# A change to a kernel

A Trainium2 kernel in Tile. Each change is traced through the code before it is run; then its result is given, and at the end why.

## The inputs

From the reference program:

~~~python
D_MODEL = 1024
BATCH = 1
SEQ = 256
DEPTH = 2
HEAD_DIM = 64
N_Q_HEADS = 8
N_KV_HEADS = 2
GQA_GROUP = N_Q_HEADS // N_KV_HEADS
ATTN_WIDTH = N_Q_HEADS * HEAD_DIM
KV_WIDTH = N_KV_HEADS * HEAD_DIM
N_CONV_GROUPS = 8
CONV_WIDTH = N_CONV_GROUPS * HEAD_DIM
MIX_WIDTH = ATTN_WIDTH + CONV_WIDTH
CONV_K = 3
WINDOW = 128
BLOCK = 128
D_FF = 2816
NORM_EPS = 1e-6
Q_END = ATTN_WIDTH
K_END = Q_END + KV_WIDTH
V_END = K_END + KV_WIDTH
CB_END = V_END + CONV_WIDTH
CC_END = CB_END + CONV_WIDTH
CH_END = CC_END + CONV_WIDTH
IN_WIDTH = CH_END
DEPTH_2 = 1
N_META = 16
GRID_W = 64
EPS = 1e-6
MLA_HEADS = 8
MLA_NOPE = 128
MLA_ROPE = 64
MLA_V = 128
MLA_Q_RANK = 256
MLA_KV_RANK = 256
MLA_WIDTH = MLA_HEADS * MLA_V
ROPE_BASE = 10000.0
Q_BLOCK = 128
NA_HEADS = 16
NA_HEAD_DIM = 64
NA_WIDTH = NA_HEADS * NA_HEAD_DIM
NA_WIN_R = 8
NA_WIN_C = 16
D_INNER = MLA_WIDTH + NA_WIDTH
IN_SIZES = (MLA_Q_RANK, MLA_KV_RANK, MLA_ROPE, MLA_WIDTH, NA_WIDTH, NA_WIDTH, NA_WIDTH, NA_WIDTH)
def setup_inputs(seed=0):
    out = dict(first_inputs(seed))
    for name, value in second_inputs(seed + 1).items():
        if name != "x":
            out[name + "_2"] = value
    return out
def setup_inputs(seed=0):
    import zlib
    import numpy as np
    out = dict(_drawn_inputs(seed))
    spreads = {}
    factors = {'attn_sink': 4.513,
     'norm_w_2': 6.012,
     'q_lat_norm_w_2': 8.0,
     'kv_lat_norm_w_2': 8.0,
     'mla_qn_w_2': 8.0,
     'mla_qpe_w_2': 8.0,
     'mla_kn_w_2': 8.0,
     'mla_kpe_w_2': 8.0,
     'na_q_norm_w_2': 8.0,
     'na_k_norm_w_2': 8.0,
     'na_meta_bias_2': 3.65}
    for name, (base, spread) in spreads.items():
        noise = np.random.default_rng([zlib.crc32(name.encode()), seed]).standard_normal(out[name].shape)
        drawn = base * np.exp(spread * noise) if base else spread * noise
        out[name] = jnp.asarray(drawn.astype(out[name].dtype))
    for name, factor in factors.items():
        out[name] = (out[name] * factor).astype(out[name].dtype)
    return out
~~~

## The kernel

This version passes the check below. Parts that the changes do not touch are left out, as marked.

~~~python
import math
from contextlib import ExitStack
import numpy as np
import concourse.bass as bass
import concourse.bacc as bacc
import concourse.tile as tile
from concourse import mybir
from concourse.bass_utils import run_bass_kernel_spmd
from concourse.masks import make_identity
F32 = mybir.dt.float32
F32R = mybir.dt.float32r
U32 = mybir.dt.uint32
AF = mybir.ActivationFunctionType
ALU = mybir.AluOpType
AX = mybir.AxisListType
PSUM = bass.MemoryType.PSUM
DRAM = bass.MemoryType.DRAM
ENG = mybir.EngineType
P = 128
D = 1024
T = 256
NM = 16
TK = T + NM
KT = D // P
DFF = 2816
NG = DFF // 256
NF = DFF // P
DEPTH = 2
NH = 8
EPS = 1e-6
BIG = 1.0e30
NAH = 16
DRN = 7
WARM = 28
G_F1, G_MX, G_F2 = 0, 16, 32
G_FIN, G_N2, G_CONV, G_LAT, G_HEAD = 48, 56, 64, 88, 92
G_ALL = 102
class Weave:
    def __init__(self, most=6):
        self.active, self.queue, self.most = [], [], most
    def add(self, gens):
        self.queue += gens
    def tick(self, start=1):
        for g in list(self.active):
            if next(g, self) is self:
                self.active.remove(g)
        while start and self.queue and len(self.active) < self.most:
            g = self.queue.pop(0)
            next(g)
            self.active.append(g)
            start -= 1
    def drain(self):
        while self.active or self.queue:
            self.tick()
class Kernel:
    def __init__(self, nc, tc, ctx, a):
        self.nc, self.tc, self.ctx, self.a = nc, tc, ctx, a
        pool = lambda name, **kw: ctx.enter_context(tc.tile_pool(name=name, **kw))
        self.cp = pool("cp", bufs=1)
        self.ring = pool("ring", bufs=1)
        self.xp = pool("xp", bufs=1)
        self.wp = pool("wp", bufs=1)
        self.sp = pool("sp", bufs=1)
        self.ps = pool("ps", bufs=1, space=PSUM)
        self.dp = pool("dp", bufs=1, space=DRAM)
        self.n = 0
        self.todo = []
    def nm(self, s):
        self.n += 1
        return f"{s}_{self.n}"
    def chunk(self, dt=F32, w=TK):
        return self.wp.tile([P, w], dt, tag="c", name=self.nm("c"), bufs=51)
    def small(self, w, tag="sm", p=P, bufs=24):
        return self.sp.tile([p, w], F32, tag=tag, name=self.nm(tag), bufs=bufs)
    def pp(self, dt=F32R):
        return self.wp.tile([P, 512], dt, tag="pp", name=self.nm("pp"), bufs=14)
    def ptile(self):
        return self.wp.tile([P, 384], F32, tag="p", name=self.nm("p"), bufs=6)
    def bank(self):
        return self.ps.tile([P, 512], F32, tag="ps", name=self.nm("ps"), bufs=8)
    def unit(self, src, pieces=1):
        nc = self.nc
        raw = self.ring.tile([P, 1024], F32, tag="wr", name=self.nm("wr"), bufs=5)
        h = self.ring.tile([P, 1024], F32R, tag="wh", name=self.nm("wh"), bufs=6)
        l = self.ring.tile([P, 1024], F32R, tag="wl", name=self.nm("wl"), bufs=6)
        n = 1024 // pieces
        for i in range(pieces):
            nc.sync.dma_start(out=raw[:, i * n:(i + 1) * n], in_=src[:, i * n:(i + 1) * n])
        for i in range(pieces):
            self.split(raw[:, i * n:(i + 1) * n], h[:, i * n:(i + 1) * n], l[:, i * n:(i + 1) * n])
        return h, l
    def mm3(self, out, a, b, start, stop, skip=False):
        mm = self.nc.tensor.matmul
        kw = dict(skip_group_check=True) if skip else {}
        mm(out, lhsT=a[0], rhs=b[0], start=start, stop=False, **kw)
        mm(out, lhsT=a[0], rhs=b[1], start=False, stop=False, **kw)
        mm(out, lhsT=a[1], rhs=b[0], start=False, stop=stop, **kw)
    def split(self, src, h, l):
        self.nc.scalar.copy(h, src)
        self.nc.vector.tensor_tensor(out=l, in0=src, in1=h.bitcast(F32), op=ALU.subtract)
    def consts(self):
        nc, cp, a = self.nc, self.cp, self.a
        t = lambda w, name, p=P, dt=F32: cp.tile([p, w] if isinstance(w, int) else [p] + w, dt, name=name)
        self.ident = t(P, "ident")
        make_identity(nc, self.ident)
        self.ones = t(P, "ones")
        nc.vector.memset(self.ones, 1.0)
        self.mhalf = t(4, "mhalf")
        nc.vector.memset(self.mhalf, -0.5)
        nc.scalar.copy(t(4, "act0"), self.mhalf)
        self.gains = t(G_ALL, "gains")
        nc.sync.dma_start(out=self.gains, in_=a["gains"])
    def warm(self, n):
        ps = self.bank()
        for _ in range(n):
            self.nc.tensor.transpose(ps[:, :P], self.ones, self.ident)
    def xT_load(self, q):
        nc = self.nc
        r = self.pp(F32)
        nc.sync.dma_start(out=r, in_=self.a["xT"][q])
        for i in range(2):
            k = 2 * q + i
            g = self.gains[:, G_F1 + k:G_F1 + k + 1]
            src = r[:, i * T:(i + 1) * T]
            nc.scalar.mul(self.xh[k][:, :T], src, g)
            nc.vector.scalar_tensor_tensor(out=self.xl[k][:, :T], in0=src, scalar=g, in1=self.xh[k][:, :T].bitcast(F32),
                                           op0=ALU.mult, op1=ALU.subtract)
    def load_x(self):
        nc = self.nc
        self.x = self.xp.tile([P, 2, D], F32, name="x")
        for t in range(2):
            nc.sync.dma_start(out=self.x[:, t, :], in_=self.a["x"][t])
        self.inv0 = [self.inv_tok(self.x[:, t, :], D) for t in range(2)]
    def late_consts(self):
        nc, cp, a = self.nc, self.cp, self.a
        t = lambda w, name, p=P, dt=F32: cp.tile([p, w] if isinstance(w, int) else [p] + w, dt, name=name)
        self.dist = t(384, "dist")
        nc.sync.dma_start(out=self.dist, in_=a["dist"])
        self.sink = t(DEPTH * NH, "sink")
        nc.sync.dma_start(out=self.sink, in_=a["sink"].partition_broadcast(P))
        self.sink8 = t(DEPTH * NH, "sink8")
        nc.vector.tensor_scalar(out=self.sink8, in0=self.sink, scalar1=8.0, scalar2=None, op0=ALU.mult)
        self.g2 = t(8, "g2")
        nc.vector.tensor_tensor(out=self.g2, in0=self.gains[:, G_FIN:G_FIN + 8], in1=self.gains[:, G_N2:G_N2 + 8], op=ALU.mult)
    def inv_tok(self, src, n, p=P):
        nc = self.nc
        s = self.small(2)
        for i in range(2):
            scr = self.pp(F32)
            nc.scalar.activation(scr[:p], src[:, i * 512:(i + 1) * 512], AF.Square, accum_out=s[:p, i:i + 1])
        nc.vector.tensor_tensor(out=s[:p, 0:1], in0=s[:p, 0:1], in1=s[:p, 1:2], op=ALU.add)
        return self.rs_tok(s[:, 0:1], n, p)
    def rs_tok(self, s, n, p=P):
        nc = self.nc
        m = self.small(1)
        nc.vector.tensor_scalar(out=m[:p], in0=s[:p], scalar1=1.0 / n, scalar2=EPS, op0=ALU.mult, op1=ALU.add)
        inv = self.small(1)
        nc.gpsimd.tensor_tensor(out=inv[:p], in0=m[:p], in1=self.mhalf[:p, :1], op=ALU.pow)
        return inv
    def new_xT(self):
        self.xh = [self.xp.tile([P, TK], F32R, tag=f"xh{k}", name=self.nm("xh")) for k in range(KT)]
        self.xl = [self.xp.tile([P, TK], F32R, tag=f"xl{k}", name=self.nm("xl")) for k in range(KT)]
    def xT_part(self, t, half, gain):
        nc = self.nc
        pss = [self.bank() for _ in range(2)]
        ks = [4 * half + i for i in range(4)]
        at = lambda i: pss[i // 2][:, (i % 2) * P:(i % 2 + 1) * P]
        cs = slice(t * P, (t + 1) * P)
        for i, k in enumerate(ks):
            nc.tensor.transpose(at(i), self.x[:, t, k * P:(k + 1) * P], self.ident)
        for i, k in enumerate(ks):
            nc.scalar.mul(self.xh[k][:, cs], at(i), gain[:, k:k + 1])
        for i, k in enumerate(ks):
            nc.vector.scalar_tensor_tensor(out=self.xl[k][:, cs], in0=at(i), scalar=gain[:, k:k + 1],
                                           in1=self.xh[k][:, cs].bitcast(F32), op0=ALU.mult, op1=ALU.subtract)
    def contract(self, items, finish, tail=4, mid=None):
        acc = {(t, half): self.bank() for half in range(2) for t in range(2)}
        n = len(items)
        got = {}
        def step(i, t, half):
            lh, w = got[i]
            self.mm3(acc[t, half], (lh[0][t], lh[1][t]),
                     (w[0][:, half * 512:half * 512 + 512], w[1][:, half * 512:half * 512 + 512]), i == 0, i == n - 1)
        for i in range(n - tail):
            got[i] = items[i]()
# ... lines 186 to 201 left out
        for half in range(2):
# ... lines 203 to 210 left out
    def flush(self, age=0):
        while self.todo and self.todo[0][0] + 1 >= age:
            self.todo.pop(0)[1]()
        for e in self.todo:
            e[0] += 1
    def residual(self, scale, gain, last=False):
        nc = self.nc
        def finish(t, half, acc):
            xs = self.x[:, t, half * 512:half * 512 + 512]
            if scale == 1.0:
# ... lines 221 to 223 left out
            if last:
                nc.sync.dma_start(out=self.a["out"][t, :, half * 512:half * 512 + 512], in_=xs)
                return
            if (t, half) == (0, 0):
                self.new_xT()
                self.inv = [None, None]
            self.todo.append([0, lambda: after(t, half)])
        def after(t, half):
            self.xT_part(t, half, gain)
            if half == 1:
                self.inv[t] = self.inv_tok(self.x[:, t, :], D)
        return finish
    def ffn(self, gu, wd, gain_next, extra=iter(()), first=False):
# ... lines 237 to 239 left out
        def act(j, banks):
            hs[j] = []
            inv = self.inv0
            for t in range(2):
                s = self.chunk()[:, :256]
                nc.scalar.activation(s, banks[t][:, :256], AF.Silu, scale=inv[t])
                h = self.chunk()[:, :256]
                nc.vector.scalar_tensor_tensor(out=h, in0=banks[t][:, 256:], scalar=inv[t], in1=s, op0=ALU.mult, op1=ALU.mult)
                hs[j].append(h)
        def mid(j):
            tb = self.bank()
            for t in range(2):
                for c in range(2):
                    nc.tensor.transpose(tb[:, c * 256 + t * P:c * 256 + (t + 1) * P], hs[j][t][:, c * P:(c + 1) * P], self.ident)
            hts[j] = self.pp(), self.pp()
            self.split(tb, *hts[j])
        def item(f):
            def get():
                w = self.unit(wd[f])
                o = (f % 2) * 256
                return tuple([x[:, o + t * P:o + (t + 1) * P] for t in range(2)] for x in hts[f // 2]), w
            return get
        down = None
        for j in range(NG):
            banks = [self.bank() for _ in range(2)]
            for q in range(4):
                if first and j == 0:
                    self.xT_load(q)
                u = self.unit(gu[j, q], 2 if first and j == 0 and q < 2 else 1)
                if first and j == 0 and q == 3:
                    self.load_x()
                for t in range(2):
                    for k in (2 * q, 2 * q + 1):
                        o = (k % 2) * 512
                        self.mm3(banks[t], (xh[k][:, t * P:(t + 1) * P], xl[k][:, t * P:(t + 1) * P]),
                                 (u[0][:, o:o + 512], u[1][:, o:o + 512]), k == 0, k == KT - 1)
                if j == 0 and q == 0 and not first:
                    self.flush()
                    self.inv0 = self.inv
                late = first and j == 1
                if late and q == 0:
                    act(0, prev)
                if q == (2 if late else 0) and j > 0:
                    mid(j - 1)
                for _ in range(2 * (q == 3) if late else (q in (1, 2) and 0 < j < NG - 1)):
                    if down is None:
                        down = self.contract([item(f) for f in range(NF)], self.residual(0.5, gain_next), mid=lambda: mid(NG - 1))
                    next(down)
            if first and j == 0:
                prev = banks
            else:
                act(j, banks)
            if j > 1:
                next(extra, None)
                next(extra, None)
        for _ in down:
            pass
    def bcast_inv(self, invs, width):
        nc = self.nc
        ps = self.bank()
        o = 0
        for inv, n in invs:
            dg = self.wp.tile([P, P], F32, tag="dg", name=self.nm("dg"), bufs=2)
            nc.vector.tensor_scalar(out=dg[:n, :n], in0=self.ident[:n, :n], scalar1=inv[:n], scalar2=None, op0=ALU.mult)
            nc.tensor.matmul(ps[:, o:o + n], lhsT=self.ones[:n, :], rhs=dg[:n, :n], start=True, stop=True)
            o += n
        return ps
    def proj_part(self, pr, ks):
        w, ps, n = pr
        for k in ks:
            self.mm3(ps[:, :n], (w[0][:, k * P:(k + 1) * P], w[1][:, k * P:(k + 1) * P]),
                     (self.xh[k][:, :n], self.xl[k][:, :n]), k == 0, k == KT - 1)
        return ps
    def proj(self, src, n):
        return self.proj_part((self.unit(src), self.bank(), n), range(KT))
    def proj_first(self, srcs):
        prs = [(self.unit(src), self.bank(), n) for src, n in srcs]
        for i, pr in enumerate(prs):
            self.proj_part(pr, range(4))
            if i == 1:
                self.flush()
        return [self.proj_part(pr, range(4, KT)) for pr in prs]
    def mixer(self, l, w_in, w_out, gain_next):
        nc = self.nc
        ib, ib2 = self.chunk()[:, :T], self.chunk()[:, :T]
        def scaled_split(ps):
            r = self.chunk()[:, :T]
            nc.vector.tensor_tensor(out=r, in0=ps[:, :T], in1=ib, op=ALU.mult)
            h, lo = self.chunk(F32R)[:, :T], self.chunk(F32R)[:, :T]
            self.split(r, h, lo)
            return h, lo
        cat, q, kv, wv = {}, {}, {}, Weave()
        def values(ps):
            vT = self.chunk()[:, :T]
            nc.vector.tensor_tensor(out=vT, in0=ps[:, :T], in1=ib, op=ALU.mult)
            kv["vT"] = vT
        def values2():
            pv = self.bank()
            for b in range(2):
                nc.tensor.transpose(pv[:, b * P:(b + 1) * P], kv["vT"][:, b * P:(b + 1) * P], self.ident)
            kv["v"] = self.chunk(F32R)[:, :T], self.chunk(F32R)[:, :T]
            self.split(pv[:, :T], *kv["v"])
# ... lines 342 to 407 left out
        def item(c):
            def get():
                w = self.unit(w_out[c])
                h, lo = cat[c]
                return ([h[:, t * P:(t + 1) * P] for t in range(2)], [lo[:, t * P:(t + 1) * P] for t in range(2)]), w
            return get
        p_k, p_q, p_v, p_q1 = self.proj_first([(w_in[c], T) for c in (0, 2, 1, 3)])
        inv = self.inv
        ps = self.bcast_inv([(inv[0], P), (inv[1], P)], T)
# ... lines 417 to 421 left out
        nc.scalar.activation(ib2, ps[:, :T], AF.Square)
        wv.add([soft(0, 0), soft(0, 1), soft(1, 0), soft(1, 1)])
        for c in (2, 3):
            q[c] = scaled_split(self.proj(w_in[2 + c], T))
            wv.add([soft(c, 0), soft(c, 1)])
            wv.tick()
        values2()
        for c in range(4):
            for _ in conv(c):
                wv.tick()
        out = self.contract([item(c) for c in (4, 5, 6, 7, 0, 1, 2, 3)], self.residual(1.0, gain_next))
        for _ in range(4):
            next(out)
            wv.tick()
        wv.drain()
        for _ in out:
            pass
    def rsqrt(self, m, p=P, w=TK):
        nc = self.nc
        y = self.chunk()[:p, :w]
        nc.scalar.activation(y, m, AF.Ln)
        nc.scalar.activation(y, y, AF.Exp, scale=-0.5)
        t = self.chunk()[:p, :w]
        nc.vector.tensor_tensor(out=t, in0=y, in1=y, op=ALU.mult)
        nc.vector.scalar_tensor_tensor(out=t, in0=t, scalar=-0.5, in1=m, op0=ALU.mult, op1=ALU.mult)
        nc.vector.scalar_tensor_tensor(out=y, in0=t, scalar=1.5, in1=y, op0=ALU.add, op1=ALU.mult)
        return y
    def block2_early(self):
        nc, cp, a, sp = self.nc, self.cp, self.a, self.sp
        t = lambda w, name, p=P, dt=F32: cp.tile([p, w] if isinstance(w, int) else [p] + w, dt, name=name)
        self.metaT = t([KT, NM], "metaT")
        nc.sync.dma_start(out=self.metaT, in_=a["metaT"])
        meta = [self.pp(F32) for _ in range(2)]
        s = t(2, "ms")
        for i in range(2):
            nc.sync.dma_start(out=meta[i][:NM], in_=a["meta"][:, i * 512:(i + 1) * 512])
            scr = self.pp(F32)
            nc.scalar.activation(scr[:NM], meta[i][:NM], AF.Square, accum_out=s[:NM, i:i + 1])
        nc.vector.tensor_tensor(out=s[:NM, 0:1], in0=s[:NM, 0:1], in1=s[:NM, 1:2], op=ALU.add)
        m = t(1, "mm")
        nc.vector.tensor_scalar(out=m[:NM], in0=s[:NM, 0:1], scalar1=1.0 / D, scalar2=EPS, op0=ALU.mult, op1=ALU.add)
        self.inv_meta = t(1, "minv")
        nc.gpsimd.tensor_tensor(out=self.inv_meta[:NM], in0=m[:NM], in1=self.mhalf[:NM, :1], op=ALU.pow)
        self.mbias = t(NAH * NM, "mbias")
        nc.sync.dma_start(out=self.mbias, in_=a["meta_bias"].partition_broadcast(P))
    def block2_tables(self):
        self.block2_early()
        yield
        yield from self.block2_consts()
        yield from self.bias_tables()
    def bias_tables(self):
        nc, a = self.nc, self.a
        self.scratch = self.dp.tile([NAH, DRN, 64 * P], F32, name="scratch")
        mask = self.cp.tile([P, P], F32, name="namask")
        nc.sync.dma_start(out=mask, in_=a["namask"])
        src = a["rel_bias"]
        flat = self.scratch.rearrange("(e h) r (q c) -> e q (h r) c", e=2, c=P)
        n = 8 * DRN
        for i in range(0, n, 4):
            tb = self.wp.tile([P, 2, TK], F32, tag="nb", name=self.nm("nb"), bufs=2).rearrange("p b c -> p (b c)")[:, :512]
            for e in range(2):
                sl = bass.AP(tensor=src.tensor, offset=src.offset + (e * n + i) * P, ap=[[0, 64], [1, 4 * P]])
                nc.gpsimd.dma_start(out=tb[64 * e:64 * e + 64], in_=sl)
            t3 = tb.rearrange("p (r c) -> p r c", c=P)
            nc.gpsimd.tensor_tensor(out=t3, in0=t3, in1=mask[:, None, :].to_broadcast([P, 4, P]), op=ALU.add)
            for e in range(2):
                nc.gpsimd.dma_start(out=flat[e][:, i:i + 4], in_=t3[64 * e:64 * e + 64])
            yield
    def block2_consts(self):
        nc, cp, a = self.nc, self.cp, self.a
        t = lambda w, name, p=P, dt=F32: cp.tile([p, w] if isinstance(w, int) else [p] + w, dt, name=name)
        self.cosT = self.chunk()
        nc.sync.dma_start(out=self.cosT, in_=a["cosT"])
        self.sinT = self.chunk()
        nc.sync.dma_start(out=self.sinT, in_=a["sinT"])
        self.perm = t(P, "perm")
        nc.sync.dma_start(out=self.perm, in_=a["perm"])
        self.ind1 = t([8, 16], "ind1")
        nc.sync.dma_start(out=self.ind1, in_=a["ind1"])
        self.ind2 = t([8, 16], "ind2")
        nc.sync.dma_start(out=self.ind2, in_=a["ind2"])
        self.id16 = t(16, "id16", 16, F32R)
        nc.vector.tensor_copy(out=self.id16, in_=self.ident[:16, :16])
        self.bt = t([8, P], "btr", 16, F32R)
        nc.vector.tensor_copy(out=self.bt.rearrange("r c (e p) -> r (c e) p", p=64), in_=self.ident[:16, :16, None].to_broadcast([16, 16, 64]))
        yield
        g = self.gains
        gh = G_HEAD
        self.gk = t(2, "gk")
        nc.vector.tensor_tensor(out=self.gk[:, 0:1], in0=g[:, gh:gh + 1], in1=g[:, gh + 2:gh + 3], op=ALU.mult)
        nc.vector.scalar_tensor_tensor(out=self.gk[:, 1:2], in0=g[:, gh + 6:gh + 7], scalar=0.125, in1=g[:, gh + 7:gh + 8], op0=ALU.mult, op1=ALU.mult)
        self.rope = {}
        for name, gi in (("q", 1), ("k", 3)):
            c = t(TK, "cos" + name)
            s = t(TK, "sin" + name)
            sw = gh + (8 if name == "q" else 9)
            nc.vector.tensor_scalar(out=c, in0=self.cosT, scalar1=g[:, gh + gi:gh + gi + 1], scalar2=None, op0=ALU.mult)
            nc.vector.tensor_scalar(out=s, in0=self.sinT, scalar1=g[:, sw:sw + 1], scalar2=None, op0=ALU.mult)
            self.rope[name] = (c, s)
            yield
    def block2(self, w2, wuq, wukv, wv, wo):
        nc = self.nc
        for k in range(KT):
            h, l = self.xh[k][:, T:TK], self.xl[k][:, T:TK]
            nw = self.gains[:, G_N2 + k:G_N2 + k + 1]
            nc.scalar.mul(h, self.metaT[:, k, :], nw)
            nc.vector.scalar_tensor_tensor(out=l, in0=self.metaT[:, k, :], scalar=nw, in1=h.bitcast(F32), op0=ALU.mult, op1=ALU.subtract)
        tb = self.cp.tile([P, TK], F32, name="totbc")
        et = self.cp.tile([P, TK], F32, name="epst")
        def totals():
            tot = []
            fg = [self.pp(F32) for _ in range(2)]
            for half in range(2):
                nc.sync.dma_start(out=fg[half], in_=self.a["final_norm"][half * 512:half * 512 + 512].partition_broadcast(P))
            for t in range(2):
                for half in range(2):
                    xs = self.x[:, t, half * 512:half * 512 + 512]
                    nc.vector.scalar_tensor_tensor(out=xs, in0=xs, scalar=inv1[t], in1=fg[half], op0=ALU.mult, op1=ALU.mult)
                inv2 = self.inv_tok(self.x[:, t, :], D)
                tt = self.small(1)
                nc.vector.tensor_tensor(out=tt, in0=inv1[t], in1=inv2, op=ALU.mult)
                tot.append(tt)
            return tot
        def raw(ps, n):
            r = self.chunk()[:, :n]
            nc.vector.tensor_tensor(out=r, in0=ps[:, :n], in1=tb[:, :n], op=ALU.mult)
            return r
        def copied(ps, n):
            r = self.chunk()[:, :n]
            nc.scalar.copy(r, ps[:, :n])
            return r
        def lat(pss, n):
            rs, sqs = [], []
            for c in range(2):
                r = copied(pss[c], n)
                s = self.chunk()[:, :n]
                nc.scalar.activation(s, pss[c][:, :n], AF.Square)
                rs.append(r)
                sqs.append(s)
            nc.vector.tensor_tensor(out=sqs[0], in0=sqs[0], in1=sqs[1], op=ALU.add)
            return rs, sqs[0]
        def lat_norm(rs, sq, n, g0):
# ... lines 564 to 569 left out
            for c in range(2):
                g = self.gains[:, g0 + c:g0 + c + 1]
                nc.vector.scalar_tensor_tensor(out=rs[c], in0=rs[c], scalar=g, in1=iv, op0=ALU.mult, op1=ALU.mult)
                h, l = self.chunk(F32R)[:, :n], self.chunk(F32R)[:, :n]
                self.split(rs[c], h, l)
                out.append((h, l))
            return out
        gate = []
        def squared(r, n):
            s = self.chunk()
            nc.scalar.activation(s[:, :n], r, AF.Square)
            if n < TK:
                nc.vector.memset(s[:, n:TK], 1.0)
            return s
        def stats(items, eps=None):
            ps = self.bank()
            for i, (r, n, two, c, s) in enumerate(items):
# ... lines 587 to 596 left out
            def spread(item):
                r, n, two, c, _ = item
                o = self.bank()
                lt = self.bt[:, c, :] if two else self.id16[:, c:c + 1].to_broadcast([16, P])
                nc.tensor.matmul(o[:, :n], lhsT=lt, rhs=h[:, :n], start=True, stop=False)
                nc.tensor.matmul(o[:, :n], lhsT=lt, rhs=l[:, :n], start=False, stop=True)
                return o[:, :n]
            return spread
        def halves(r):
            h, l = self.chunk(F32R)[:, :r.shape[1]], self.chunk(F32R)[:, :r.shape[1]]
            self.split(r, h, l)
            return h, l
        def normed(item, spread, gain=None):
            r = item[0]
            o = spread(item)
            if gain is None:
                nc.vector.tensor_tensor(out=r, in0=o, in1=r, op=ALU.mult)
            else:
                nc.vector.scalar_tensor_tensor(out=r, in0=r, scalar=gain, in1=o, op0=ALU.mult, op1=ALU.mult)
            return halves(r)
        def roped(item, spread, which):
            r, n = item[0], item[1]
            cs, sn = self.rope[which]
            ps = self.bank()
            nc.tensor.matmul(ps[:, :n], lhsT=self.perm, rhs=r, start=True, stop=True)
            t = self.chunk()[:, :n]
            nc.vector.tensor_tensor(out=t, in0=ps[:, :n], in1=sn[:, :n], op=ALU.mult)
            nc.vector.tensor_tensor(out=r, in0=r, in1=cs[:, :n], op=ALU.mult)
            nc.vector.tensor_tensor(out=r, in0=r, in1=t, op=ALU.add)
            o = spread(item)
            nc.vector.tensor_tensor(out=r, in0=o, in1=r, op=ALU.mult)
            return halves(r)
        kts = ((0, P), (P, P), (T, NM))
        kpe = []
        def mla_up(g):
            def up(u, j, x, n):
                ps = self.bank()
                for k in range(2):
                    o = j * 256 + k * P
                    self.mm3(ps[:, :n], (u[0][:, o:o + P], u[1][:, o:o + P]), x[k], k == 0, k == 1)
                r = copied(ps, n)
                return r, n, squared(ps[:, :n], n)
# ... lines 639 to 681 left out
            wv_.active.append(ready())
        def probs(src, dst, sc, mx, act):
            nm = self.small(1)
            nc.vector.tensor_scalar(out=nm, in0=mx, scalar1=-sc, scalar2=None, op0=ALU.mult)
            su = self.small(1)
            nc.scalar.activation(dst, src, AF.Exp, bias=nm, scale=sc, accum_out=su)
            rd = self.small(1)
            nc.vector.reciprocal(rd, su)
            if act:
                nc.scalar.mul(dst, dst, rd)
            else:
                nc.vector.tensor_scalar(out=dst, in0=dst, scalar1=rd, scalar2=None, op0=ALU.mult)
        def transposed(ps2):
            pa, pb = self.bank(), self.bank()
            for b in range(2):
                for i, (o, n) in enumerate(kts):
                    dst = pa[:, i * T + b * P:i * T + b * P + P] if i < 2 else pb[:NM, b * P:(b + 1) * P]
                    nc.tensor.transpose(dst, ps2[b][:, o:o + n], self.ident)
            h, l = self.pp(), self.pp()
            self.split(pa, h, l)
            h2, l2 = self.chunk(F32R)[:NM, :T], self.chunk(F32R)[:NM, :T]
            self.split(pb[:NM, :T], h2, l2)
            return [(h[:, :T], l[:, :T]), (h[:, T:], l[:, T:]), (h2, l2)]
        def pv(pts, v):
            po = self.bank()
            for i in range(3):
                self.mm3(po[:, :T], v[i], pts[i], i == 0, i == 2)
            return po
# ... lines 710 to 769 left out
        def na_bias(hd):
            bias = self.wp.tile([P, 2, TK], F32, tag="nb", name=self.nm("nb"), bufs=2)
            sc = self.scratch[hd]
            for b in range(2):
                for q in range(2):
                    r = 3 - 2 * b - q
                    src = bass.AP(tensor=sc.tensor, offset=sc.offset + r * 64 * P + 63, ap=[[P - 1, 64], [64 * P, 4], [1, 64]])
                    nc.gpsimd.dma_start(out=bias[64 * q:64 * q + 64, b, :T].rearrange("p (r c) -> p r c", c=64), in_=src)
                nc.gpsimd.tensor_copy(out=bias[:, b, T:TK], in_=self.mbias[:, hd * NM:(hd + 1) * NM])
            return bias
# ... lines 780 to 808 left out
        def item(c):
            def get():
                w = self.unit(wo[c])
                h, lo = y[c]
                return ([h[:, t * P:(t + 1) * P] for t in range(2)], [lo[:, t * P:(t + 1) * P] for t in range(2)]), w
            return get
# ... lines 815 to 823 left out
        def gates(n):
            for _ in range(n):
                ps = self.proj(w2[29 + g_at[0]], T)
                g = raw(ps, T)
                nc.scalar.activation(g, g, AF.Silu)
                gate.append(g)
                g_at[0] += 1
                tick()
        pg = self.proj(w2[29], T)
        ps = self.bcast_inv([(tot[0], P), (tot[1], P), (self.inv_meta, NM)], TK)
        nc.scalar.copy(tb, ps[:, :TK])
        kpe_r = raw(pk, TK)
        nc.vector.tensor_tensor(out=et, in0=tb, in1=tb, op=ALU.mult)
        nc.vector.reciprocal(et, et)
        nc.vector.tensor_scalar(out=et, in0=et, scalar1=EPS, scalar2=None, op0=ALU.mult)
        g = raw(pg, T)
        nc.scalar.activation(g, g, AF.Silu)
        gate.append(g)
        g_at[0] = 1
        gates(2)
# ... lines 844 to 846 left out
        for _ in mla_up(0):
            tick()
        gates(2)
        for _ in na_proj(0):
            tick()
        gates(2)
        for _ in mla_up(1):
            tick()
        gates(2)
        for _ in na_proj(1):
            tick()
        gates(4)
        for b in (2, 3):
            for _ in na_proj(b):
                tick()
        out = self.contract([item(c) for c in range(16)], self.residual(1.0, None, last=True))
        for c in range(12):
            while c not in y:
                tick()
            next(out)
            tick()
        wv_.drain()
        for _ in out:
            pass
    def run(self):
        a = self.a
        self.consts()
        self.new_xT()
        self.warm(WARM)
        g = self.gains
        for l in range(DEPTH):
            self.ffn(a["gu1"][l], a["wd1"][l], g[:, G_MX + 8 * l:G_MX + 8 * l + 8], first=l == 0)
            if l == 0:
                self.late_consts()
            self.mixer(l, a["w_in"][l], a["w_out"][l], g[:, G_F2 + 8 * l:G_F2 + 8 * l + 8])
            self.ffn(a["gu2"][l], a["wd2"][l], g[:, G_F1 + 8:G_F1 + 16] if l == 0 else self.g2,
                     self.block2_tables() if l == 0 else iter(()))
        self.block2(a["w_in2"], a["wuq"], a["wukv"], a["wv"], a["w_out2"])
def prepare(inp):
    f = np.float32
    A = {}
    x = np.asarray(inp["x"])[0]
    A["x"] = x.reshape(2, P, D)
    A["xT"] = x.T.reshape(4, 2, P, T).transpose(0, 2, 1, 3).reshape(4, P, 2 * T)
    cols = lambda v: np.asarray(v).reshape(-1, P).T
    conv = np.asarray(inp["conv_w"])
    lane = lambda v: np.tile(np.asarray(v)[0], P // np.asarray(v)[0].size)
    roll = lambda v: np.tile(np.concatenate([np.asarray(v)[0][32:], np.asarray(v)[0][:32]]), 2)
# ... lines 895 to 897 left out
    A["gains"] = np.concatenate(
        [cols(inp["ffn1_norm"]), cols(inp["mix_norm"]), cols(inp["ffn2_norm"]), cols(inp["final_norm"]),
         cols(inp["norm_w_2"]), cols(conv), cols(inp["q_lat_norm_w_2"]), cols(inp["kv_lat_norm_w_2"]),
         np.stack(heads, 1)], axis=1)
    assert A["gains"].shape == (P, G_ALL)
    def gu(wg, wu):
        w = np.stack([np.asarray(wg), np.asarray(wu)], 1)
        w = w.reshape(DEPTH, 2, 4, 2, P, NG, 256)
        return w.transpose(0, 5, 2, 4, 3, 1, 6).reshape(DEPTH, NG, 4, P, 1024)
    A["gu1"] = gu(inp["ffn1_wg"], inp["ffn1_wu"])
    A["gu2"] = gu(inp["ffn2_wg"], inp["ffn2_wu"])
    A["wd1"] = np.asarray(inp["ffn1_wd"]).reshape(DEPTH, NF, P, D)
    A["wd2"] = np.asarray(inp["ffn2_wd"]).reshape(DEPTH, NF, P, D)
    def chunks(w):
        return w.reshape(KT, P, -1, P).transpose(2, 1, 0, 3).reshape(-1, P, 1024)
    w_in = np.asarray(inp["w_in"])
    pair = np.concatenate([np.arange(64 * h, 64 * h + 64) for c in range(4) for h in (c, c + 4)])
    order = [np.arange(512, 640), np.arange(640, 768), pair]
    for c in range(4):
        for base in (1280, 1792, 768):
            order.append(np.arange(base + c * P, base + (c + 1) * P))
    order = np.concatenate(order)
    A["w_in"] = np.stack([chunks(w_in[l][:, order]) for l in range(DEPTH)])
    rows = np.concatenate([pair, np.arange(512, 1024)])
    A["w_out"] = np.asarray(inp["w_out"])[:, rows].reshape(DEPTH, KT, P, D)
    A["sink"] = np.asarray(inp["attn_sink"]).reshape(-1)
    i = np.arange(P)[:, None]
    j = np.arange(2 * P)[None]
    d = i + P - j
    d = np.where((d >= 0) & (d < P), d, BIG).astype(f)
# ... lines 928 to 933 left out
    o2 = [np.arange(256, 512), kpe, kpe, np.arange(0, 256), np.arange(2624, 3648), np.arange(1600, 2624),
          np.arange(3648, 4672), np.arange(576, 1600), np.arange(4672, 5696)]
    A["w_in2"] = chunks(w2[:, np.concatenate(o2)])
    uq = np.asarray(inp["w_uq_2"])[0].reshape(2, P, 8, 192)
    nope = uq[..., :128].transpose(1, 2, 0, 3)
    pe = uq[..., 128:].reshape(2, P, 4, 128).transpose(1, 2, 0, 3)
    wuq = np.concatenate([nope, pe], axis=1).reshape(P, 3, 1024)
    A["wuq"] = wuq.transpose(1, 0, 2)
    ukv = np.asarray(inp["w_ukv_2"])[0].reshape(2, P, 8, 256)
    A["wukv"] = ukv[..., :128].transpose(1, 2, 0, 3).reshape(P, 2, 1024).transpose(1, 0, 2)
    A["wv"] = ukv[..., 128:].reshape(2, P, 1024)
    A["w_out2"] = np.asarray(inp["w_out_2"])[0].reshape(16, P, D)
    rb = np.asarray(inp["na_rel_bias_2"])[0]
    pad = np.zeros((NAH, DRN, P), f)
    pad[:, :, 63 - 15:63 + 16] = rb[:, 4:4 + DRN]
    A["rel_bias"] = pad
    A["meta_bias"] = np.asarray(inp["na_meta_bias_2"])[0].reshape(-1)
    col = np.arange(64)
    c0 = np.clip(col - 8, 0, 48)
    ok = (col[None] >= c0[:, None]) & (col[None] < c0[:, None] + 16)
    mask = np.full((64, P), -BIG, f)
    for q in range(64):
        mask[q, 63 - q:127 - q] = np.where(ok[q], 0.0, -BIG)
    A["namask"] = np.tile(mask, (2, 1))
    inv_freq = f(10000.0) ** (-(np.arange(0, 64, 2, dtype=f) / f(64)))
    pos = np.concatenate([np.arange(NM, NM + T), np.arange(NM)]).astype(f)
    ang = (pos[:, None] * inv_freq[None]).astype(np.float64)
    A["cosT"] = np.tile(np.cos(ang).T.astype(f), (4, 1))
    A["sinT"] = np.tile(np.sin(ang).T.astype(f), (4, 1))
    perm = np.zeros((P, P), f)
    for b in range(2):
        for i in range(32):
            perm[64 * b + 32 + i, 64 * b + i] = -1.0
            perm[64 * b + i, 64 * b + 32 + i] = 1.0
    A["perm"] = perm
    ind1 = np.zeros((P, 8, 16), f)
    ind2 = np.zeros((P, 8, 16), f)
    for c in range(8):
        ind1[:, c, c] = 1.0 / 128
        ind2[:64, c, 2 * c] = 1.0 / 64
        ind2[64:, c, 2 * c + 1] = 1.0 / 64
    A["ind1"], A["ind2"] = ind1, ind2
    return {k: np.ascontiguousarray(v) for k, v in A.items()}
def build(nc, arrays):
    a = {k: nc.dram_tensor(k, v.shape, mybir.dt.from_np(v.dtype), kind="ExternalInput").ap() for k, v in arrays.items()}
    a["out"] = nc.dram_tensor("out", (2, P, D), F32, kind="ExternalOutput").ap()
    with tile.TileContext(nc) as tc, ExitStack() as ctx:
        with tc.manual_schedule(engines={ENG.PE, ENG.Pool, ENG.SP}):
            Kernel(nc, tc, ctx, a).run()
def kernel(**inputs):
    nc = bacc.Bacc("TRN2", target_bir_lowering=False, num_devices=1)
    arrays = prepare(inputs)
    build(nc, arrays)
    r = run_bass_kernel_spmd(nc, [arrays], core_ids=[0])
    return r.results[0]["out"].reshape(1, T, D)
~~~

## The check

Each version is built for the chip and then run in the instruction-level simulator with its race detector on. The run must end, and the outputs must be finite and agree with the reference within bounds. A version can fail by a data race, a semaphore race, a deadlock, NaN or inf, wrong values, a read of memory that it has not written, or a refusal by the build. The simulator fills memory that was never written with NaN and refuses most reads of bytes that still belong to an earlier tile. Tile gives a tile its slot at its first write; tiles of one tag take their slots in the order in which the code first writes them, while other ready work may be reordered; a deadlock over slots is found when the kernel is built. The race detector takes semaphore waits and drains, with what follows from them, as order. Queue order serves between TensorE's matmuls and transposes, except in the row-tile case below; on another engine it does not order a compute instruction's write after an earlier compute instruction's read, whatever the distance. It also counts as data races, when nothing orders them, two engines on one PSUM bank and 32-partition quadrant, reads included; two matmuls from different row tiles of one tiling mode into one bank and quadrant; and two Pool instructions in which different Q7 cores both read or both write the same 16 partitions, the cores being counted from each operand's start partition. A wait on an engine's compute instruction covers its earlier compute instructions. Most reads of SBUF or PSUM bytes last written under another tensor's name are refused, padding included.

## Change 1, to the kernel above

~~~diff
--- before.py
+++ after.py
@@ -32,6 +32,7 @@
 NAH = 16
 DRN = 7
 WARM = 28
+AHEAD, AHEAD_LOAD = 2, 4
 G_F1, G_MX, G_F2 = 0, 16, 32
 G_FIN, G_N2, G_CONV, G_LAT, G_HEAD = 48, 56, 64, 88, 92
 G_ALL = 102
@@ -52,8 +53,18 @@
     def drain(self):
         while self.active or self.queue:
             self.tick()
+class Ref:
+    def __init__(self, name, idx=()):
+        self.name, self.idx = name, idx
+    def __getitem__(self, i):
+        return Ref(self.name, self.idx + (i if isinstance(i, tuple) else (i,)))
 class Kernel:
-    def __init__(self, nc, tc, ctx, a):
+    def __init__(self, nc, tc, ctx, a, plan=None):
+        self.plan, self.asked = plan, []
+        self.at = self.n_load = self.n_split = 0
+        self.ahead, self.ahead_load = AHEAD, AHEAD_LOAD
+        self.pre = {}
+        self.raws, self.units = [], []
         self.nc, self.tc, self.ctx, self.a = nc, tc, ctx, a
         pool = lambda name, **kw: ctx.enter_context(tc.tile_pool(name=name, **kw))
         self.cp = pool("cp", bufs=1)
@@ -78,17 +89,48 @@
         return self.wp.tile([P, 384], F32, tag="p", name=self.nm("p"), bufs=6)
     def bank(self):
         return self.ps.tile([P, 512], F32, tag="ps", name=self.nm("ps"), bufs=8)
-    def unit(self, src, pieces=1):
-        nc = self.nc
-        raw = self.ring.tile([P, 1024], F32, tag="wr", name=self.nm("wr"), bufs=5)
-        h = self.ring.tile([P, 1024], F32R, tag="wh", name=self.nm("wh"), bufs=6)
-        l = self.ring.tile([P, 1024], F32R, tag="wl", name=self.nm("wl"), bufs=6)
-        n = 1024 // pieces
+    def unit(self, src, pieces=1, mid=lambda: None):
+        key = (src.name, src.idx)
+        if self.plan is None:
+            self.pre.pop(len(self.asked), lambda: None)()
+            self.asked.append((key, pieces))
+            raw, h, l = self.ring_tiles()
+            self.load(raw, key, pieces)
+            mid()
+            self.split(raw, h, l)
+            return h, l
+        i = self.at
+        self.at += 1
+        assert self.plan[i][0] == key, (i, key, self.plan[i])
+        n = len(self.plan)
+        while self.n_load < min(i + 1 + self.ahead + self.ahead_load, n):
+            self.pre.pop(self.n_load, lambda: None)()
+            raw = self.ring.tile([P, 1024], F32, tag="wr", name=self.nm("wr"), bufs=5)
+            self.load(raw, *self.plan[self.n_load])
+            self.raws.append(raw)
+            self.n_load += 1
+        mid()
+        while self.n_split < min(i + 1 + self.ahead, n):
+            raw, pc = self.raws.pop(0), self.plan[self.n_split][1]
+            h = self.ring.tile([P, 1024], F32R, tag="wh", name=self.nm("wh"), bufs=6)
+            l = self.ring.tile([P, 1024], F32R, tag="wl", name=self.nm("wl"), bufs=6)
+            w = 1024 // pc
+            for j in range(pc):
+                self.split(raw[:, j * w:(j + 1) * w], h[:, j * w:(j + 1) * w], l[:, j * w:(j + 1) * w])
+            self.units.append((h, l))
+            self.n_split += 1
+        return self.units.pop(0)
+    def load(self, raw, key, pieces):
+        src = self.a[key[0]]
+        for i in key[1]:
+            src = src[i]
+        w = 1024 // pieces
         for i in range(pieces):
-            nc.sync.dma_start(out=raw[:, i * n:(i + 1) * n], in_=src[:, i * n:(i + 1) * n])
-        for i in range(pieces):
-            self.split(raw[:, i * n:(i + 1) * n], h[:, i * n:(i + 1) * n], l[:, i * n:(i + 1) * n])
-        return h, l
+            self.nc.sync.dma_start(out=raw[:, i * w:(i + 1) * w], in_=src[:, i * w:(i + 1) * w])
+    def ring_tiles(self):
+        return (self.ring.tile([P, 1024], F32, tag="wr", name=self.nm("wr"), bufs=5),
+                self.ring.tile([P, 1024], F32R, tag="wh", name=self.nm("wh"), bufs=6),
+                self.ring.tile([P, 1024], F32R, tag="wl", name=self.nm("wl"), bufs=6))
     def mm3(self, out, a, b, start, stop, skip=False):
         mm = self.nc.tensor.matmul
         kw = dict(skip_group_check=True) if skip else {}
@@ -114,30 +156,35 @@
         ps = self.bank()
         for _ in range(n):
             self.nc.tensor.transpose(ps[:, :P], self.ones, self.ident)
-    def xT_load(self, q):
+    def load_x(self):
         nc = self.nc
-        r = self.pp(F32)
-        nc.sync.dma_start(out=r, in_=self.a["xT"][q])
+        self.x = self.xp.tile([P, 2, D], F32, name="x")
+        self.xt = [self.pp(F32) for _ in range(4)]
+        def piece(q):
+            self.pre[q] = lambda: nc.sync.dma_start(out=self.xt[q], in_=self.a["xT"][q])
+        def rows(t):
+            self.pre[4 + t] = lambda: nc.sync.dma_start(out=self.x[:, t, :], in_=self.a["x"][t])
+        for q in range(4):
+            piece(q)
+        for t in range(2):
+            rows(t)
+        self.inv0 = [None, None]
+    def xT_split(self, q):
+        nc = self.nc
         for i in range(2):
             k = 2 * q + i
             g = self.gains[:, G_F1 + k:G_F1 + k + 1]
-            src = r[:, i * T:(i + 1) * T]
+            src = self.xt[q][:, i * T:(i + 1) * T]
             nc.scalar.mul(self.xh[k][:, :T], src, g)
             nc.vector.scalar_tensor_tensor(out=self.xl[k][:, :T], in0=src, scalar=g, in1=self.xh[k][:, :T].bitcast(F32),
                                            op0=ALU.mult, op1=ALU.subtract)
-    def load_x(self):
-        nc = self.nc
-        self.x = self.xp.tile([P, 2, D], F32, name="x")
-        for t in range(2):
-            nc.sync.dma_start(out=self.x[:, t, :], in_=self.a["x"][t])
-        self.inv0 = [self.inv_tok(self.x[:, t, :], D) for t in range(2)]
     def late_consts(self):
         nc, cp, a = self.nc, self.cp, self.a
         t = lambda w, name, p=P, dt=F32: cp.tile([p, w] if isinstance(w, int) else [p] + w, dt, name=name)
         self.dist = t(384, "dist")
-        nc.sync.dma_start(out=self.dist, in_=a["dist"])
+        nc.gpsimd.dma_start(out=self.dist, in_=a["dist"])
         self.sink = t(DEPTH * NH, "sink")
-        nc.sync.dma_start(out=self.sink, in_=a["sink"].partition_broadcast(P))
+        nc.gpsimd.dma_start(out=self.sink, in_=a["sink"].partition_broadcast(P))
         self.sink8 = t(DEPTH * NH, "sink8")
         nc.vector.tensor_scalar(out=self.sink8, in0=self.sink, scalar1=8.0, scalar2=None, op0=ALU.mult)
         self.g2 = t(8, "g2")
@@ -263,11 +310,18 @@
         for j in range(NG):
             banks = [self.bank() for _ in range(2)]
             for q in range(4):
+                if first and j == 0 and q == 0:
+                    self.load_x()
+                    self.ahead, self.ahead_load = 0, 2
                 if first and j == 0:
-                    self.xT_load(q)
-                u = self.unit(gu[j, q], 2 if first and j == 0 and q < 2 else 1)
-                if first and j == 0 and q == 3:
-                    self.load_x()
+                    u = self.unit(gu[j, q], 2 if q < 2 else 1, lambda: self.xT_split(q))
+                else:
+                    u = self.unit(gu[j, q])
+                if first and j == 0 and q == 1:
+                    self.ahead_load = AHEAD_LOAD
+                if first and (j, q) in ((0, 3), (1, 0)):
+                    self.inv0[j] = self.inv_tok(self.x[:, j, :], D)
+                    self.ahead = j + 1
                 for t in range(2):
                     for k in (2 * q, 2 * q + 1):
                         o = (k % 2) * 512
@@ -450,11 +504,11 @@
         nc, cp, a, sp = self.nc, self.cp, self.a, self.sp
         t = lambda w, name, p=P, dt=F32: cp.tile([p, w] if isinstance(w, int) else [p] + w, dt, name=name)
         self.metaT = t([KT, NM], "metaT")
-        nc.sync.dma_start(out=self.metaT, in_=a["metaT"])
+        nc.gpsimd.dma_start(out=self.metaT, in_=a["metaT"])
         meta = [self.pp(F32) for _ in range(2)]
         s = t(2, "ms")
         for i in range(2):
-            nc.sync.dma_start(out=meta[i][:NM], in_=a["meta"][:, i * 512:(i + 1) * 512])
+            nc.gpsimd.dma_start(out=meta[i][:NM], in_=a["meta"][:, i * 512:(i + 1) * 512])
             scr = self.pp(F32)
             nc.scalar.activation(scr[:NM], meta[i][:NM], AF.Square, accum_out=s[:NM, i:i + 1])
         nc.vector.tensor_tensor(out=s[:NM, 0:1], in0=s[:NM, 0:1], in1=s[:NM, 1:2], op=ALU.add)
@@ -463,7 +517,7 @@
         self.inv_meta = t(1, "minv")
         nc.gpsimd.tensor_tensor(out=self.inv_meta[:NM], in0=m[:NM], in1=self.mhalf[:NM, :1], op=ALU.pow)
         self.mbias = t(NAH * NM, "mbias")
-        nc.sync.dma_start(out=self.mbias, in_=a["meta_bias"].partition_broadcast(P))
+        nc.gpsimd.dma_start(out=self.mbias, in_=a["meta_bias"].partition_broadcast(P))
     def block2_tables(self):
         self.block2_early()
         yield
@@ -473,7 +527,7 @@
         nc, a = self.nc, self.a
         self.scratch = self.dp.tile([NAH, DRN, 64 * P], F32, name="scratch")
         mask = self.cp.tile([P, P], F32, name="namask")
-        nc.sync.dma_start(out=mask, in_=a["namask"])
+        nc.gpsimd.dma_start(out=mask, in_=a["namask"])
         src = a["rel_bias"]
         flat = self.scratch.rearrange("(e h) r (q c) -> e q (h r) c", e=2, c=P)
         n = 8 * DRN
@@ -491,15 +545,15 @@
         nc, cp, a = self.nc, self.cp, self.a
         t = lambda w, name, p=P, dt=F32: cp.tile([p, w] if isinstance(w, int) else [p] + w, dt, name=name)
         self.cosT = self.chunk()
-        nc.sync.dma_start(out=self.cosT, in_=a["cosT"])
+        nc.gpsimd.dma_start(out=self.cosT, in_=a["cosT"])
         self.sinT = self.chunk()
-        nc.sync.dma_start(out=self.sinT, in_=a["sinT"])
+        nc.gpsimd.dma_start(out=self.sinT, in_=a["sinT"])
         self.perm = t(P, "perm")
-        nc.sync.dma_start(out=self.perm, in_=a["perm"])
+        nc.gpsimd.dma_start(out=self.perm, in_=a["perm"])
         self.ind1 = t([8, 16], "ind1")
-        nc.sync.dma_start(out=self.ind1, in_=a["ind1"])
+        nc.gpsimd.dma_start(out=self.ind1, in_=a["ind1"])
         self.ind2 = t([8, 16], "ind2")
-        nc.sync.dma_start(out=self.ind2, in_=a["ind2"])
+        nc.gpsimd.dma_start(out=self.ind2, in_=a["ind2"])
         self.id16 = t(16, "id16", 16, F32R)
         nc.vector.tensor_copy(out=self.id16, in_=self.ident[:16, :16])
         self.bt = t([8, P], "btr", 16, F32R)
@@ -512,8 +566,8 @@
         nc.vector.scalar_tensor_tensor(out=self.gk[:, 1:2], in0=g[:, gh + 6:gh + 7], scalar=0.125, in1=g[:, gh + 7:gh + 8], op0=ALU.mult, op1=ALU.mult)
         self.rope = {}
         for name, gi in (("q", 1), ("k", 3)):
-            c = t(TK, "cos" + name)
-            s = t(TK, "sin" + name)
+            c = t(TK, "rope_cos_" + name)
+            s = t(TK, "rope_sin_" + name)
             sw = gh + (8 if name == "q" else 9)
             nc.vector.tensor_scalar(out=c, in0=self.cosT, scalar1=g[:, gh + gi:gh + gi + 1], scalar2=None, op0=ALU.mult)
             nc.vector.tensor_scalar(out=s, in0=self.sinT, scalar1=g[:, sw:sw + 1], scalar2=None, op0=ALU.mult)
@@ -532,7 +586,7 @@
             tot = []
             fg = [self.pp(F32) for _ in range(2)]
             for half in range(2):
-                nc.sync.dma_start(out=fg[half], in_=self.a["final_norm"][half * 512:half * 512 + 512].partition_broadcast(P))
+                nc.gpsimd.dma_start(out=fg[half], in_=self.a["final_norm"][half * 512:half * 512 + 512].partition_broadcast(P))
             for t in range(2):
                 for half in range(2):
                     xs = self.x[:, t, half * 512:half * 512 + 512]
@@ -875,13 +929,13 @@
         self.warm(WARM)
         g = self.gains
         for l in range(DEPTH):
-            self.ffn(a["gu1"][l], a["wd1"][l], g[:, G_MX + 8 * l:G_MX + 8 * l + 8], first=l == 0)
+            self.ffn(Ref("gu1")[l], Ref("wd1")[l], g[:, G_MX + 8 * l:G_MX + 8 * l + 8], first=l == 0)
             if l == 0:
                 self.late_consts()
-            self.mixer(l, a["w_in"][l], a["w_out"][l], g[:, G_F2 + 8 * l:G_F2 + 8 * l + 8])
-            self.ffn(a["gu2"][l], a["wd2"][l], g[:, G_F1 + 8:G_F1 + 16] if l == 0 else self.g2,
+            self.mixer(l, Ref("w_in")[l], Ref("w_out")[l], g[:, G_F2 + 8 * l:G_F2 + 8 * l + 8])
+            self.ffn(Ref("gu2")[l], Ref("wd2")[l], g[:, G_F1 + 8:G_F1 + 16] if l == 0 else self.g2,
                      self.block2_tables() if l == 0 else iter(()))
-        self.block2(a["w_in2"], a["wuq"], a["wukv"], a["wv"], a["w_out2"])
+        self.block2(*[Ref(n) for n in ("w_in2", "wuq", "wukv", "wv", "w_out2")])
 def prepare(inp):
     f = np.float32
     A = {}
@@ -974,12 +1028,24 @@
         ind2[64:, c, 2 * c + 1] = 1.0 / 64
     A["ind1"], A["ind2"] = ind1, ind2
     return {k: np.ascontiguousarray(v) for k, v in A.items()}
+class Stop(Exception):
+    pass
+MAN = {ENG.PE, ENG.Pool, ENG.SP, ENG.Activation, ENG.DVE}
 def build(nc, arrays):
+    try:
+        build1(bacc.Bacc("TRN2", target_bir_lowering=False, num_devices=1), arrays)
+    except Stop as e:
+        plan = e.args[0]
+    build1(nc, arrays, plan)
+def build1(nc, arrays, plan=None):
     a = {k: nc.dram_tensor(k, v.shape, mybir.dt.from_np(v.dtype), kind="ExternalInput").ap() for k, v in arrays.items()}
     a["out"] = nc.dram_tensor("out", (2, P, D), F32, kind="ExternalOutput").ap()
     with tile.TileContext(nc) as tc, ExitStack() as ctx:
-        with tc.manual_schedule(engines={ENG.PE, ENG.Pool, ENG.SP}):
-            Kernel(nc, tc, ctx, a).run()
+        with tc.manual_schedule(engines=MAN if plan else {ENG.PE, ENG.Pool, ENG.SP}):
+            k = Kernel(nc, tc, ctx, a, plan)
+            k.run()
+            if plan is None:
+                raise Stop(k.asked)
 def kernel(**inputs):
     nc = bacc.Bacc("TRN2", target_bir_lowering=False, num_devices=1)
     arrays = prepare(inputs)
~~~

### Trace

1. Hunks in order.
- `AHEAD, AHEAD_LOAD = 2, 4`; `Ref` holds a name and indices; `Kernel` gains counters.
- `unit`: with a plan, loads into tag "wr" (`bufs=5`) run up to unit `i + ahead + ahead_load`, splits into "wh"/"wl" (`bufs=6`) up to `i + ahead`.
- `load_x`/`xT_split`: four "pp" tiles `xt`; the x DMAs become `pre` hooks keyed 0 to 5.
- Constant loads move from `nc.sync` to `nc.gpsimd`.
- `ffn`: start-up values of `ahead`, `ahead_load`; `inv0[j]` formed at (0,3) and (1,0).
- Rope tiles renamed; `run` passes `Ref`s.
- `build` traces twice; the second trace has `MAN`, which adds Activation and DVE to the manual schedule.

2. Does the plan match? The first trace records `(key, pieces)` and raises `Stop`; `ExitStack` and the context let it through to `except Stop`. Call order of `unit` does not depend on `plan`, so the assert holds. `Ref` supports only indexing; `gu[j, q]`, `wd[f]`, `w_in[c]`, `w2[29]` fit. Uses in `conv`, `mla_up`, `na_proj` are left out.

3. Start-up by hand, first `ffn`.
- i=0: ahead 0, load 2: loads units 0 to 2, with `pre` 0 to 2 writing `xt[0..2]`; `xT_split(0)`; split of unit 0.
- i=1: load bound 4, unit 3 and `xt[3]`; split 1. Then `ahead_load = 4`.
- i=2: bound 7, units 4, 5, 6, with `pre` 4, 5 writing `x[:, 0]`, `x[:, 1]`; split 2.
- i=3: bound 8; split 3; `inv_tok(x[:, 0])`; ahead 1.
- i=4: bound 10; splits 4, 5; `inv0[1]`; ahead 2.
- i=5: bound 12; splits 6, 7.
Each `xt[q]` is written before `xT_split(q)`; x before `inv_tok`; `inv0[1]` is set before `act(0, prev)` later in the same trip. No unwritten read here.

4. Do the "wr" slots cycle? At call i the loads reach unit i+6 before splits reach i+2. Load of unit m needs the slot of m-5, freed by split m-5. Load i+6 needs split i+1, written in call i-1: closed. At i=2, load 6 needs split 1 (done). At i=4, load 9 needs split 4, written after it, on ACT and DVE. SP stalls until split 4, which needs load 4 and a "wh" slot, both earlier. At i=5, load 11 needs split 6, likewise. The SP queue holds only weights, the x hooks, `gains` and the `out` stores; the stores come after the last load. No cycle through SP.

5. Do the "wh"/"wl" slots cycle? Split of unit m needs a free slot; where units are released in order that is the slot of unit m-6, free once its last matmul is done. Call i splits unit i+2, so in that case it needs unit i-4 finished. ACT and DVE now run in written order, so in that case, if a matmul on unit i-4 is written after call i and needs ACT or DVE work written after that split, the wait is circular. The rule: at most four units may be held when the next `unit` is called, or the remaining work must need nothing later from ACT/DVE.

6. `proj_first` in `mixer`: `prs = [(self.unit(src), self.bank(), n) ...]` for four sources, calls u..u+3. Splits reach u+5 and need units up to u-1, the last `wd` units of the `contract` before. Their matmuls were written earlier: `for _ in down: pass` ends before `mixer`. Live: u..u+5, exactly six. The `flush` at `i == 1` writes `xT_part` on ACT/DVE after these splits; those splits need only earlier PE work. The next call u+4 splits u+6 and needs unit u, whose `range(4, KT)` part is already written, and needs only `xh` from the flush written before. Closed with zero margin.

7. `contract` with `tail=4`: `for i in range(n - tail): got[i] = items[i]()`; the tail lines are left out. Even four tail units v..v+3 held together would give splits only to v+5, needing up to v-1, a unit used before. In `ffn`, `down` interleaves with `gu` units. `next(down)` runs twice per j for j = 1 to 9, 18 steps = `NF - tail` = 22 - 4. Each `gu` unit is used at once. If each step finishes its own unit, nothing is held across calls. The `mid` hook in the tail and its place against the fetches are unseen. With `tail=4` the count is again at most six live. `block2`'s `proj_first` source count and the `wuq`/`wukv`/`wv` units held across `tick()` are also left out; a unit held over more than four further calls might hang there.

8. PSUM banks under fixed order. Tag "ps" has 8 slots; during `down`, `acc` holds four, `banks` two, `tb` one. For `late`: at j=1 `banks` takes two more while `prev` is held: four, with `acc` not yet allocated. `act(0, prev)` at q=0 precedes `mid(0)` at q=2 and `contract` at q=3. At j≥2 new `banks` are first written by PE while the previous pair waits for `act`, written before: 4+2+2 = 8; `mid(j-1)` needs a ninth only after `act(j-1)` released its pair, written earlier. Closed. `xT_part` takes two banks after `acc` pieces finish in `finish`, whose PSUM read is written before `flush`.

9. `xh`/`xl` with one slot per tag: `new_xT` in `finish`; the first write in `xT_part` needs the old tile's matmuls done. In `ffn` all `gu` matmuls are written before the tail; in `mixer` all projections precede `contract`. Same for the order ACT sees. In `ffn` at j=0, q=0, `flush` follows the matmuls on k=0,1 for both t; what `contract` already flushed is unseen.

10. Other rotating tags ("c" 51, "pp" 14, "sm" 24) with ACT/DVE in written order: a first write blocks only if the tag is full of tiles released by later-written work. `cosT`/`sinT` hold two "c" tiles only until the rope products. The four `xt` tiles are released by `xT_split`. The peaks in `block2` cannot be counted from printed lines; the written order is itself a sequential program, valid when live tiles in that order fit `bufs`.

11. Moved DMAs: plain fp32 to fp32 copies, with broadcast sources, from GpSimd; the Trainium skill's page "DMA: Bandwidth & Descriptors" allows a repeating source and treats GpSimd as the more flexible path. On the in-order Pool queue `cosT`, `meta`, `fg` wait for "c"/"pp" slots freed by earlier work, and sit beside `pow` instructions whose inputs are written earlier. Tile places the waits for readers. Ring sizes are unchanged, so SBUF does not grow.

12. Weighing. No fault is certain in the printed lines. Values are unchanged, since `self.units.pop(0)` returns units in plan order. The riskiest new access is the early split into "wh"/"wl" with ACT and DVE fixed in order; `min(i + 1 + self.ahead, n)` with ahead 2 and four held units fills `bufs=6` exactly. A build-time deadlock in the unseen `block2` or tail code is the main alternative; a pass is forecast.

Verdict before the run: it passes the check (chance of passing: 62 in 100).

### Result

The version passed the check.

## Why change 1 passed

A near version deadlocked:

~~~text
DeadlockException: Deadlock detected!
Tile wr_768_3500 (needed by I-3501, InstDMACopy from kernel.py::129) is waiting for a slot of tag 'wr' of pool 'ring' (bufs=5); all of that tag's slots are held by wr_744_3380, wr_747_3398, wr_750_3416, wr_753_3434, wr_762_3473.
Tile sink_3468 (needed by I-3470, InstTensorScalarPtr from kernel.py::573) is waiting for a slot of tag 'sink' (without tag= or offset=, a tile's tag is its name) of pool 'cp' (bufs=1); all of that tag's slots are held by sink_1683.
If the tiles on a line above must be live at the same time, raise bufs= for their tag or give some of them another tag.
  line 1052, in kernel: build(nc, arrays)
[cut]
~~~

From that version to this one:

~~~diff
--- before.py
+++ after.py
@@ -567,6 +567,6 @@
         self.rope = {}
         for name, gi in (("q", 1), ("k", 3)):
-            c = t(TK, "cos" + name)
-            s = t(TK, "sin" + name)
+            c = t(TK, "rope_cos_" + name)
+            s = t(TK, "rope_sin_" + name)
             sw = gh + (8 if name == "q" else 9)
             nc.vector.tensor_scalar(out=c, in0=self.cosT, scalar1=g[:, gh + gi:gh + gi + 1], scalar2=None, op0=ALU.mult)
~~~

The message states the rule that decides the case: without `tag=`, a tile's tag is its name, and pool "cp" has `bufs=1`. In the near version `t(TK, "sin" + name)` with `name == "k"` gives "sink". That is the tag of `self.sink = t(DEPTH * NH, "sink")` in `late_consts`. The message shows `sink_3468` waiting on the slot held by `sink_1683`.

The only printed reader of `self.sink` is the `sink8` product. The holder is therefore likely kept by a left-out reader, such as `soft` in layer 1's `mixer`, written after `block2_tables`.

The passing kernel before the change has the same collision. DVE was outside its manual schedule, so the multiply into the rope tile could likely be put off until the slot came free. With `ENG.DVE` in `MAN` the multiply keeps its written place and blocks the splits behind it. That likely explains why five `wr` tiles stay held and `wr_768_3500` waits.

`"rope_sin_" + name` gives "rope_sin_k", a tag of its own. The `cos` rename is not shown to be needed (not run alone). The other tight place is `min(i + 1 + self.ahead, n)`: four held units plus two split ahead fill `bufs=6` of "wh"/"wl".

On a chip. No chip run of this version is shown, and a pass in the simulator leaves that open.

The trace in hindsight. The forecast was right, but it missed the line that keeps this version from deadlock. Step 1 noted "Rope tiles renamed" and no step tested it; step 10 never checked "cp" names for shared tags. Steps 4 to 6 closed the ring and decided the forecast. Step 4's list of the SP queue (weights, the x hooks, `gains` and the `out` stores) matches every printed `nc.sync` line; left-out code may add others, so its "only" was unproven, not false. Step 5's rule is one too high: call i splits up to unit i+2, so the unit it returns and the two split ahead take three of the six slots, and at most three units may still be held when the next `unit` is called, four with the one it returns. Step 7's "more than four further calls" is the wrong test: what counts is how many units are held at once, not over how many calls one is held. Step 11's "SBUF does not grow" is false: the rename adds one "cp" tag. Steps 7, 9 and 10 rested on left-out lines; the pass settles those slot doubts for the build.

To carry over. When a change puts an engine into written order, list the names of untagged tiles in `bufs=1` pools, including names built by string concatenation. Within one such SBUF or PSUM pool, for tiles without `offset=` or a `bufs=` of their own, a shared name is a shared slot, and the later tile's first write blocks that engine while the earlier tile is still held.
